# A change to a kernel

A Trainium2 kernel in raw Bass. Each change is traced through the code before it is run; then its result is given, and at the end why.

## The inputs

From the reference program:

~~~python
D_MODEL = 1024
BATCH = 1
SEQ = 512
DEPTH = 2
GRID_W = 64
CTX_LEN = 256
GDN_DK = 128
GDN_DV = 128
GDN_W = D_MODEL // 2
GDN_HEADS = GDN_W // GDN_DV
FNET_W = D_MODEL // 4
FNET_GROUPS = 4
FNET_GDIM = FNET_W // FNET_GROUPS
CONV_W = D_MODEL // 4
CONV_GROUPS = 4
MIX_W = GDN_W + FNET_W + CONV_W
SHORT_CONV = 3
CONV_K = 31
CHUNK = 64
QKV_OFF = 0
Z_OFF = 3 * GDN_W
A_OFF = Z_OFF + GDN_W
B_OFF = A_OFF + 2 * GDN_HEADS
F_OFF = B_OFF + 2 * GDN_HEADS
C_OFF = F_OFF + FNET_W
IN_W = C_OFF + 2 * CONV_W
PEER_HEADS = 8
PEER_NKEYS = 128
PEER_EXPERTS = PEER_NKEYS * PEER_NKEYS
PEER_TOPK = 16
PEER_DQ = 256
PEER_DH = PEER_DQ // 2
PEER_BLOCK = 128
EPS = 1e-6
NEG = -1e30
kernel_name = "hybrid_gdn_fnet_conformer_peer_dit"
_drawn_inputs = setup_inputs
def setup_inputs(seed: int = 0) -> dict:
    key = jax.random.key(seed)
    ks = jax.random.split(key, 24)
    D = D_MODEL
    nrm = lambda k, shape, s: jax.random.normal(k, shape, jnp.float32) * s
    dt = jnp.exp(jax.random.uniform(ks[11], (DEPTH, 2, GDN_HEADS), jnp.float32,
                                    math.log(1e-3), math.log(1e-1)))
    return {
        "x": nrm(ks[0], (BATCH, SEQ, D), 1.0),
        "c": nrm(ks[1], (BATCH, D), 1.0),
        "ctx": nrm(ks[2], (BATCH, CTX_LEN, D), 1.0),
        "c_ctx": nrm(ks[3], (D,), 1.0),
        "w_mod": nrm(ks[4], (DEPTH, D, 6 * D), 0.5 * D ** -0.5),
        "b_mod": nrm(ks[5], (DEPTH, 6 * D), 0.01),
        "norm1": 1.0 + nrm(ks[6], (DEPTH, D), 0.02),
        "norm2": 1.0 + nrm(ks[7], (DEPTH, D), 0.02),
        "w_in": nrm(ks[8], (DEPTH, D, IN_W), D ** -0.5),
        "conv_qkv": nrm(ks[9], (DEPTH, SHORT_CONV, 3 * GDN_W), SHORT_CONV ** -0.5),
        "a_log": jnp.log(jax.random.uniform(ks[10], (DEPTH, 2, GDN_HEADS), jnp.float32, 1.0, 16.0)),
        "dt_bias": dt + jnp.log(-jnp.expm1(-dt)),
        "gdn_norm": 1.0 + nrm(ks[12], (DEPTH, GDN_DV), 0.02),
        "dw_w": nrm(ks[13], (DEPTH, CONV_K, CONV_W), CONV_K ** -0.5),
        "dw_b": nrm(ks[14], (DEPTH, CONV_W), 0.02),
        "gn_w": 1.0 + nrm(ks[15], (DEPTH, CONV_W), 0.02),
        "gn_b": nrm(ks[16], (DEPTH, CONV_W), 0.02),
        "w_out": nrm(ks[17], (DEPTH, MIX_W, D), MIX_W ** -0.5),
        "peer_wq": nrm(ks[18], (DEPTH, D, PEER_HEADS * PEER_DQ), D ** -0.5),
        "peer_keys": nrm(ks[19], (DEPTH, PEER_HEADS, 2, PEER_NKEYS, PEER_DH), PEER_DH ** -0.5),
        "peer_u": nrm(ks[20], (DEPTH, PEER_EXPERTS, D), D ** -0.5),
        "peer_v": nrm(ks[21], (DEPTH, PEER_EXPERTS, D), 1.0),
        "final_norm": 1.0 + nrm(ks[22], (D,), 0.02),
    }
def setup_inputs(seed=0):
    import zlib
    import numpy as np
    out = dict(_drawn_inputs(seed))
    spreads = {}
    factors = {'c_ctx': 2.688,
     'gdn_norm': 3.255,
     'dw_b': 2.849,
     'gn_w': 3.179,
     'gn_b': 3.343,
     'final_norm': 2.821}
    for name, (base, spread) in spreads.items():
        noise = np.random.default_rng([zlib.crc32(name.encode()), seed]).standard_normal(out[name].shape)
        drawn = base * np.exp(spread * noise) if base else spread * noise
        out[name] = __import__('jax').numpy.asarray(drawn.astype(out[name].dtype))
    for name, factor in factors.items():
        out[name] = (out[name] * factor).astype(out[name].dtype)
    return out
~~~

## The kernel

This version passes the check below. Parts that the changes do not touch are left out, as marked.

~~~python
import concourse.bass as bass
from concourse import mybir
from contextlib import ExitStack, contextmanager
FP32 = mybir.dt.float32
U32 = mybir.dt.uint32
ALU = mybir.AluOpType
ACT = mybir.ActivationFunctionType
AXX = mybir.AxisListType.X
P = 128
D = 1024
KD = D // P
SEQ, CTX = 512, 256
# ... lines 13 to 27 left out
PH, NKEYS, TOPK = 8, 128, 16
HP = 2 * PH
SLOTS = PH * TOPK
# ... lines 31 to 44 left out
        at = CONSTS.index(name) * P
        return self.cst[:, at:at + P]
    def packed(self, name):
        at = PACKED_AT + PACKED.index(name) * 2 * CHUNK
        return self.cst[:, at:at + 2 * CHUNK].rearrange("p (d n) -> p d n", d=2)
    def c2(self, name):
        at = CONSTS.index(name) * P
# ... lines 52 to 87 left out
    at = r * MOD_COLS + j * MOD_N
    return kit.b_mod[L:L + 1, at:at + MOD_N]
def mod_store(kit, L, r, j):
    at = r * MOD_COLS + j * MOD_N
# ... lines 92 to 155 left out
        sc = sb("sc", [P, ns, D])
# ... lines 157 to 262 left out
        self.h, self.eid, self.gw = kit.hc[:, j % 2, :], kit.eid[:, j % 2, :], kit.gw[:, j % 2, :]
# ... lines 264 to 341 left out
def projection(nc, kit, L, first, hT, qkvT, zs, ab, fT, acc):
# ... lines 343 to 352 left out
    with ExitStack() as mem, phase(nc, kit, "w0", "w1", "w2", "wz_in", "proj_ready", "proj_read", "p_ready",
# ... lines 354 to 363 left out
        at = KD * ZA
# ... lines 365 to 378 left out
        with nc.Block() as block:
# ... lines 380 to 437 left out
            def _(act):
# ... lines 439 to 444 left out
                def silu(c):
                    act.wait_ge(y_ready, c + 1)
                    cols = slice(segments(c)[0][0], T)
# ... lines 448 to 485 left out
            def _(dve):
# ... lines 487 to 513 left out
                for c in range(NQKV):
# ... lines 515 to 519 left out
                    cols = slice(segments(c)[0][0], T)
# ... lines 521 to 554 left out
def projection_latents(nc, kit, L, h_d, hT, qkvT, zs, ab, fT, acc, held):
# ... lines 556 to 565 left out
    with ExitStack() as mem, phase(nc, kit, "w0", "w1", "w2", "wz_in", "proj_ready", "proj_read", "y_ready", "y_used",
# ... lines 567 to 578 left out
        at = KD * ZA
        aT, gT, pT, yT = (two(at + i * 2 * SEQ) for i in range(4))
        sq, root = aT, kit.arena[:, at + 2 * SEQ:at + 3 * SEQ]
        at = PL_SPREAD
# ... lines 583 to 587 left out
        with nc.Block() as block:
# ... lines 589 to 647 left out
            def _(act):
# ... lines 649 to 659 left out
                for c in range(NF):
# ... lines 661 to 664 left out
                    elif n < NQKV:
# ... lines 666 to 801 left out
        gate_c, gain, sc, sh = (kit.arena[:, (2 + i) * D:(3 + i) * D] for i in range(4))
        xb = kit.arena[:, 6 * D:8 * D].rearrange("p (i n) -> p i n", n=D)
        at = PL_FT + 4 * SEQ
# ... lines 805 to 1050 left out
def branches(nc, kit, L, first, fT, acc, mixT, ab, gate):
# ... lines 1052 to 1057 left out
    with ExitStack() as mem, phase(nc, kit, "rows_in", "e_alog", "arg_ready", "exp_ready", "dft_in", "mean_ready",
# ... lines 1059 to 1069 left out
        at = (RING + 1) * MOD_COLS if L == 0 else 0
# ... lines 1071 to 1076 left out
        cols = [(slice(s[0] - lo, s[0] + s[1] - lo), b, s[1]) for b, s in enumerate(segs)]
        every = slice(0, T - lo)
# ... lines 1079 to 1201 left out
def place(s, d):
    CC, NCH = CTX // CHUNK, T // CHUNK
    c = s if d == 0 else (CC - 1 - s if s < CC else NCH - 1 + CC - s)
    return c // 2, c % 2, slice(CHUNK * (c % 2), CHUNK * (c % 2 + 1))
def step_of(d, t, half):
    return next(s for s in range(T // CHUNK) if place(s, d)[0:2] == (t, half))
def gdn_tiles(nc, kit, L, first, hT, qkvT, gate, kt, us, wT, qkd, decs, dts):
# ... lines 1209 to 1212 left out
    with ExitStack() as mem, phase(
# ... lines 1214 to 1242 left out
        half_rows = [slice(C * c, C * (c + 1)) for c in range(2)]
        last_level = lambda t, d: 2 * NL * t + 2 * (NL - 1) + d + 1
        with nc.Block() as block:
            @block.tensor
            def _(pe):
                def turn_rows(t):
                    tok = slice(t * P, (t + 1) * P)
# ... lines 1250 to 1298 left out
                for t in range(NT):
                    for n in range(NL):
# ... lines 1301 to 1327 left out
                        if t + 1 < NT:
                            if n == 0:
                                turn_rows(t + 1)
                            elif n == 2:
# ... lines 1332 to 1347 left out
            def _(act):
# ... lines 1349 to 1381 left out
                for t in range(NT):
                    for n in range(NL):
# ... lines 1384 to 1387 left out
                        if t + 1 < NT:
                            if n == 0:
                                copy_rows(t + 1)
                            elif n == 2:
# ... lines 1392 to 1401 left out
            def _(dve):
# ... lines 1403 to 1428 left out
                for t in range(NT):
                    for n in range(NL):
# ... lines 1431 to 1438 left out
                        elif t + 1 < NT and n == 3:
# ... lines 1440 to 1446 left out
            def _(pool):
# ... lines 1448 to 1471 left out
                def block_of(t, n):
# ... lines 1473 to 1476 left out
                    elif n == 1:
                        if t:
                            pool.wait_ge(w_ready, 2 * NL * t)
                    elif n == 2:
# ... lines 1481 to 1503 left out
def gdn_scan(nc, kit, L, first, hT, qkvT, kt, us, wT, qkd, decs, dts, o):
# ... lines 1505 to 1515 left out
    with ExitStack() as mem, phase(nc, kit, "zeroed", "v_ready", "s_ready", "vo_ready", "vnew_ready", "os_ready",
# ... lines 1517 to 1535 left out
        def whole_output(eng, c):
            t, half = divmod(c, 2)
            R = slice(CHUNK * half, CHUNK * (half + 1))
            return eng.tensor_tensor(o[R, t], us[R, step_of(0, t, half)], us[R, step_of(1, t, half)], ALU.add)
        with nc.Block() as block:
            @block.sync
            def _(sp):
# ... lines 1543 to 1559 left out
                for n in range(MODS):
# ... lines 1561 to 1566 left out
                    elif n == 2 * KD - 1:
# ... lines 1568 to 1575 left out
            def _(pe):
# ... lines 1577 to 1583 left out
                for s in range(NCH):
# ... lines 1585 to 1592 left out
                    if s >= S0:
                        if s > S0:
                            pe.wait_ge(o_ready, s - S0)
                        for h in range(H):
                            for d, (t, half, R) in enumerate(at):
                                tok = slice(t * P + R.start, t * P + R.stop)
# ... lines 1599 to 1609 left out
                    last.then_inc(s_ready, 1)
                    if s >= S0:
                        for h in range(H):
                            for d, (t, half, R) in enumerate(at):
                                last = nc.tensor.matmul(bank(2)[R, h, :], qkd[R, t, d, h, :], vn[R, s % 2, h, :],
                                                        start=True, stop=True)
                        last.then_inc(os_ready, 1)
                    if 2 * s < MODS:
                        mod_product(2 * s + 1)
            @block.vector
            def _(dve):
                link = linker(dve, dve_step)
                def mod_add(r):
                    dve.wait_ge(mod_bias_in[r % 2], 32 * MOD_GROUPS * (r // 2 + 1))
                    dve.wait_ge(mod_prod, KD * (r + 1))
                    for j in range(MOD_GROUPS):
                        sums = row[32 * j:32 * j + 2, r % 2, :]
                        nc.vector.tensor_tensor(sums, sums, ps[32 * j:32 * j + 2, 6 + r % 2, :], ALU.add
                                                ).then_inc(mod_rows, 1)
                nc.vector.memset(S[:], 0.0).then_inc(zeroed, 1)
                for s in range(NCH):
                    dve.wait_ge(v_ready, s + 1)
                    if s >= S0 + 2:
                        dve.wait_ge(os_ready, s - 1 - S0)
                    nc.vector.tensor_tensor(vn[:, s % 2], us[:, s], bank(0), ALU.subtract).then_inc(vnew_ready, 1)
                    if s >= S0:
                        dve.wait_ge(vo_ready, s - S0 + 1)
                        link(nc.vector.tensor_tensor(part[:], bank(1), over(decs[:, s, 0, :]), ALU.mult))
                    dve.wait_ge(decayed, s + 1)
                    dve.wait_ge(s_ready, s + 1)
                    nc.vector.tensor_tensor(S[:].rearrange("p d h n -> p (d h n)"),
                                            Sd[:].rearrange("p d h n -> p (d h n)"),
                                            ps[:, 4:6, :].rearrange("p b n -> p (b n)"), ALU.add
                                            ).then_inc(state_ready, 1)
                    if s >= S0:
                        dve.wait_ge(os_ready, s - S0 + 1)
                        dve.wait_ge(vnew_ready, s + 1)
                        nc.vector.tensor_tensor(us[:, s], part[:], bank(2), ALU.add).then_inc(o_ready, 1)
                        for c in ready_at.get(s, [])[0:1] if s == NCH - 1 else ():
                            dve.wait_ge(o_ready, s - S0 + 1)
                            whole_output(nc.vector, c).then_inc(whole, 1)
                    if nxt and s in ADD_AT:
                        mod_add(ADD_AT.index(s))
            @block.scalar
            def _(act):
                for s in range(NCH):
                    if s >= 2:
                        act.wait_ge(s_ready, s - 1)
                    for d in range(2):
                        t, half, R = place(s, d)
                        for h in range(H):
                            last = nc.scalar.activation(tail[R, s % 2, h, :], kt[R, t, h, :], ACT.Copy,
                                                        scale=decs[R, s, 1, h:h + 1])
                    last.then_inc(tail_ready, 1)
            @block.gpsimd
            def _(pool):
                done = 0
                pool.wait_ge(zeroed, 1)
                for s in range(NCH + 1):
                    if s < NCH:
                        if s:
                            pool.wait_ge(state_ready, s)
                        if done:
                            pool.wait_ge(whole2, done)
                        nc.gpsimd.tensor_tensor(Sd[:], S[:], dts[:, s][:, :, :, None].to_broadcast([P, 2, H, P]),
                                                ALU.mult).then_inc(decayed, 1)
                    for c in ready_at.get(s - 1, [])[0 if s < NCH else 1:]:
                        pool.wait_ge(decayed, min(s + 1, NCH))
                        pool.wait_ge(o_ready, s - S0)
                        if done:
                            pool.wait_ge(whole2, done)
# ... lines 1681 to 1687 stand in the diff
    spare = qkvT[:, :, :].rearrange("p c n -> p (c n)")
    return {"eq": spare[:, 0:EQ_N], "s": spare[:, EQ_N:2 * D].rearrange("p (a n) -> p a n", a=4),
            "mod": spare[:, 2 * D:4 * D].rearrange("p (a n) -> p a n", a=2),
            "keysT": spare[:, 4 * D:6 * D].rearrange("p (h n) -> p h n", n=P)}
class Scoring:
    def __init__(self, nc, kit, L, before, sems, dve_step, bufs):
        self.nc, self.kit, self.L, self.before = nc, kit, L, before
        self.start = 2 * HEADS_AHEAD * before
        self.tops = self.softs = self.numbers = 0
        (self.ss_ready, self.ms_ready, self.root_ready, self.h_ready, self.h_turned, self.hT_ready, self.q_ready,
         self.q_copied, self.s_ready, self.s_copied, self.picked, self.top_ready, self.soft_ready, self.num_ready,
         self.eid_ready) = sems
        self.link = linker(nc.vector, dve_step)
        self.ss, self.hT, self.q_sb, self.s_sb, self.keysT = (bufs[n] for n in ("ss", "hT", "q", "s", "keysT"))
        self.sv, self.sif, self.fv, self.gn, self.gsum = (bufs[n] for n in ("sv", "sif", "fv", "gn", "gsum"))
        self.placef, self.eq, self.num, self.mod = (bufs[n] for n in ("placef", "eq", "num", "mod"))
        self.si, self.fi, self.place = (bufs[n] for n in ("si", "fi", "place"))
        self.gain, self.rest = self.eq[:, 0:D], self.eq[:, D:D + TOPK * TOPK]
        self.cand = self.eq[:, D + TOPK * TOPK:D + 2 * TOPK * TOPK]
        self.fi_flat = self.fi.rearrange("p h k -> p (h k)")
    def square(self, j, x):
        self.nc.scalar.activation(self.kit.hc[:, j % 2, :], x, ACT.Square, accum_out=self.ss[:, 0:1]
                                  ).then_inc(self.ss_ready, 1)
    def root(self, j):
        self.nc.scalar.wait_ge(self.ms_ready, j - self.before + 1)
        self.nc.scalar.activation(self.ss[:, 2:3], self.ss[:, 1:2], ACT.Sqrt).then_inc(self.root_ready, 1)
    def hT_copy(self, j):
        self.nc.scalar.wait_ge(self.h_turned, j - self.before + 1)
        self.nc.scalar.activation(self.hT.rearrange("p k n -> p (k n)"),
                                  self.kit.ps[:, 2:4, :].rearrange("p b n -> p (b n)"), ACT.Copy
                                  ).then_inc(self.hT_ready, 1)
    def query_copy(self, j, q):
        self.nc.scalar.wait_ge(self.q_ready, j * HP + q - self.start + 1)
        self.nc.scalar.activation(self.q_sb[:, q % 2, :], self.kit.ps[:, 4 + q % 2, 0:P], ACT.Copy
                                  ).then_inc(self.q_copied, 1)
    def scores_copy(self, j, q):
        n = j * HP + q - self.start
        self.nc.scalar.wait_ge(self.s_ready, n + 1)
        if n >= 4:
            self.nc.scalar.wait_ge(self.picked, n - 3)
        self.nc.scalar.activation(self.s_sb[:, q % 4, :], self.kit.ps[:, 6 + q % 2, 0:P], ACT.Copy
                                  ).then_inc(self.s_copied, 1)
    def exponentials(self, heads):
        self.tops += 1
        self.nc.scalar.wait_ge(self.top_ready, self.tops)
        self.nc.scalar.activation(self.gn[:, heads, :], self.gn[:, heads, :], ACT.Exp).then_inc(self.soft_ready, 1)
    def turn_h(self, j):
        self.nc.tensor.wait_ge(self.h_ready, j - self.before + 1)
        for i in range(KD):
            last = self.nc.tensor.transpose(self.kit.ps[:, 2 + i // 4, (i % 4) * P:(i % 4 + 1) * P],
                                            self.kit.hc[:, j % 2, i * P:(i + 1) * P], self.kit.c("ident"))
        last.then_inc(self.h_turned, 1)
    def query(self, j, q):
        n = j * HP + q - self.start
        if q == 0:
            self.nc.tensor.wait_ge(self.hT_ready, j - self.before + 1)
        if n >= 2:
            self.nc.tensor.wait_ge(self.q_copied, n - 1)
        for i in range(KD):
            last = self.nc.tensor.matmul(self.kit.ps[:, 4 + q % 2, 0:P], self.kit.wq[:, i, q * P:(q + 1) * P],
                                         self.hT[:, i, :], start=i == 0, stop=i == KD - 1)
        last.then_inc(self.q_ready, 1)
    def scores(self, j, q):
        n = j * HP + q - self.start
        self.nc.tensor.wait_ge(self.q_copied, n + 1)
        if n >= 2:
            self.nc.tensor.wait_ge(self.s_copied, n - 1)
        self.nc.tensor.matmul(self.kit.ps[:, 6 + q % 2, 0:P], self.q_sb[:, q % 2, :], self.keysT[:, q, :],
                              start=True, stop=True).then_inc(self.s_ready, 1)
    def norm(self, j):
        self.nc.vector.wait_ge(self.ss_ready, j - self.before + 1)
# ... lines 1759 to 1792 left out
    def less_max(self, heads):
        n = heads.stop - heads.start
        self.nc.vector.tensor_tensor(self.gn[:, heads, :], self.fv[:, heads, :],
                                     self.fv[:, heads, 0:1].to_broadcast([P, n, TOPK]), ALU.subtract
                                     ).then_inc(self.top_ready, 1)
    def softmax(self, j, heads):
        nc, link, n = self.nc, self.link, heads.stop - heads.start
        self.softs += 1
        nc.vector.wait_ge(self.soft_ready, self.softs)
        link(nc.vector.tensor_reduce(self.gsum[:, 0, heads], self.gn[:, heads, :], AXX, ALU.add))
        link(nc.vector.reciprocal(self.gsum[:, 1, heads], self.gsum[:, 0, heads]))
        link(nc.vector.tensor_tensor(self.kit.gw[:, j % 2, :].rearrange("p (h k) -> p h k", k=TOPK)[:, heads, :],
                                     self.gn[:, heads, :],
                                     self.gsum[:, 1, heads][:, :, None].to_broadcast([P, n, TOPK]), ALU.mult))
    def matches(self, parts):
        return self.gain[:, 0:SLOTS // parts * TOPK]
    def place_of(self, part, side, parts):
        nc, link, m = self.nc, self.link, SLOTS // parts
        n = slice(part * m, (part + 1) * m)
# ... lines 1812 to 1817 left out
    def key_there(self, part, side, parts):
        m = PH // parts
# ... lines 1820 to 1822 left out
    def key_number(self, part, side, parts):
        n = slice(part * SLOTS // parts, (part + 1) * SLOTS // parts)
        self.link(self.nc.vector.tensor_reduce(self.num[:, side, n],
                                               self.matches(parts).rearrange("p (a b) -> p a b", b=TOPK), AXX, ALU.add))
    def expert_number(self, j, part=0, parts=1):
        nc, num = self.nc, self.num
        n = slice(part * SLOTS // parts, (part + 1) * SLOTS // parts)
# ... lines 1830 to 1835 left out
def mix_out(nc, kit, L, tiles, o, mixT, qkvT, zs, z0, w, rows, e_in):
# ... lines 1837 to 1840 left out
    UNITS = 2 * HEADS_AHEAD
# ... lines 1842 to 1847 left out
    with ExitStack() as mem, phase(nc, kit, "gates_in", "x0", "x1", "sum_sq", "root_sq", "y_ready",
# ... lines 1849 to 1861 left out
        bufs = {**score_rows(qkvT),
                "hT": qkvT[:, :, :].rearrange("p c n -> p (c n)")[:, 8 * D:9 * D].rearrange("p (k n) -> p k n", k=KD),
                "q": sb("q", [P, 2, P])[:], "sv": sb("sv", [P, HP, TOPK])[:],
                "sif": sb("sif", [P, HP, TOPK])[:], "fv": sb("fv", [P, PH, TOPK])[:], "gn": sb("gn", [P, PH, TOPK])[:],
                "num": sb("num", [P, 2, SLOTS])[:], "placef": sb("placef", [P, SLOTS])[:], "ss": sb("ss", [P, 4])[:],
                "gsum": sb("gsum", [P, 2, PH])[:], "si": sb("si", [P, HP, TOPK], U32)[:],
                "fi": sb("fi", [P, PH, TOPK], U32)[:], "place": sb("place", [P, SLOTS], U32)[:]}
        sc = Scoring(nc, kit, L, 0, score_sems, dve_step, bufs)
# ... lines 1870 to 1881 left out
        def load_w(sp, half):
            cols = slice(half * 512, (half + 1) * 512)
            sp.dma_start(w[:, :, cols], kit.w_out[L, :, cols].rearrange("(k p) n -> p k n", p=P)
                         ).then_inc(w_in[half], 16)
        def load_wq(sp, part):
            cols = slice(part * 512, (part + 1) * 512)
            sp.dma_start(kit.wq[:, :, cols], kit.peer_wq[L, :, cols].rearrange("(k p) n -> p k n", p=P)
                         ).then_inc(wq_in[part], 16)
        with nc.Block() as block:
# ... lines 1891 to 1921 left out
            def _(pe):
# ... lines 1923 to 1930 left out
                def product(q):
# ... lines 1932 to 1936 left out
                    elif gated_for(q):
# ... lines 1938 to 1969 left out
            def _(act):
# ... lines 1971 to 2009 left out
                sc.exponentials(slice(0, HEADS_AHEAD))
            @block.vector
            def _(dve):
                def gained(i):
                    sc.link(nc.vector.tensor_tensor(zs[:, tiles[i] - z0, :].rearrange("p (h n) -> p h n", h=H),
                                                    zs[:, tiles[i] - z0, :].rearrange("p (h n) -> p h n", h=H),
                                                    gain[:, None, :].to_broadcast([P, H, P]), ALU.mult))
                def normed(i):
                    t = tiles[i]
                    dve.wait_ge(root_sq, i + 1)
                    sc.link(nc.vector.reciprocal(sq[:, i, 2, :], sq[:, i, 1, :]))
                    for h in range(H):
                        last = nc.vector.scalar_tensor_tensor(out=o[:, t, h, :], in0=o[:, t, h, :],
                                                              scalar=sq[:, i, 2, h:h + 1], in1=zs[:, t - z0, h * P:(h + 1) * P],
                                                              op0=ALU.mult, op1=ALU.mult)
                    last.then_inc(y_ready, 1)
                    dve.wait_ge(y_ready, i + 1)
                def add(q):
                    i, half = divmod(q, 2)
                    cols = slice(half * 512, (half + 1) * 512)
                    if half == 0:
                        dve.wait_ge(x_in[i % 2], 16 * (i // 2 + 1))
                        dve.wait_ge(gates_in, 16 + 16 * sum(i >= n for n in turns))
                    dve.wait_ge(prod_ready, q + 1)
                    if q >= 2:
                        dve.wait_ge(sum_ready, q - 1)
                    nc.vector.tensor_tensor(yb[:, half, :], ps[:, bank_of(q), :], gate_c[:, cols], ALU.mult
                                            ).then_inc(gated, 1)
                    dve.wait_ge(gated, q + 1)
                    nc.vector.tensor_tensor(xb[:, i % 2, cols], xb[:, i % 2, cols], yb[:, half, :], ALU.add
                                            ).then_inc(sum_ready, 1)
                gained(0)
                gained(1)
                gained(2)
                normed(0)
                gained(3)
                for i in range(1, EARLY):
                    normed(i)
                add(0)
                add(1)
                for i in range(EARLY, n_tiles):
                    gained(i)
                sc.norm(0)
                sc.modulate(0, xb[:, 0, :], mod_in, 32)
                for i in range(EARLY, n_tiles):
                    normed(i)
                for h in range(HEADS_AHEAD):
                    sc.pick(0, 2 * h)
                    sc.pick(0, 2 * h + 1)
                    sc.combine(h)
                    if h == HEADS_AHEAD - 1:
                        sc.less_max(slice(0, HEADS_AHEAD))
                    if h % 2:
                        for side in range(2):
                            sc.place_of(h // 2, side, PARTS)
                            sc.key_there(h // 2, side, PARTS)
                            sc.key_number(h // 2, side, PARTS)
                        sc.expert_number(0, h // 2, PARTS)
                    if 2 + h < HALVES:
                        add(2 + h)
                sc.softmax(0, slice(0, HEADS_AHEAD))
                for q in range(2 + HEADS_AHEAD, HALVES):
                    add(q)
            @block.gpsimd
            def _(pool):
                pool.wait_ge(sc.eid_ready, 1)
                pool.wait_ge(prod_ready, HALVES)
                for g in range(AHEAD):
                    nc.gpsimd.indirect_dma_start(
                        rows[g], None, kit.experts.rearrange("l e d -> (l e) d"),
                        bass.IndirectOffsetOnAxis(kit.eid[:, 0, g:g + 1], 0)).then_inc(e_in[g], 16)
def peer(nc, kit, L, tiles, here, qkvT, rows, e_in, room, held):
    N, M = len(tiles), here
    DIAGS = 3
    R_AT = 0
# ... lines 2085 to 2091 stand in the diff
    p_at = lambda j: q_at(j) + 2 * q_step(j) - 2
    c_at = lambda j: p_at(j) + q_step(j) + 2
    n_at = lambda j: [c_at(j) + 2 * q_step(j) * 3 + 1, c_at(j) + 2 * q_step(j) * 7 + 1]
    e_at = lambda j: n_at(j)[1] + 12
    late_pick = lambda n: LATE_AT + (n + 2) * LATE_STEP - 2
    late_part = lambda h: late_pick(2 * (h - HEADS_AHEAD) + 1) + 3
    late_numbers = PH // 2 - HEADS_AHEAD // 2
    stream = lambda j: int(tiles[j] >= NC)
    fresh = lambda j: j == 0 or stream(j) != stream(j - 1)
    loads = lambda j: j >= 1 and fresh(j)
    n_loads = lambda j: sum(loads(i) for i in range(j + 1))
    n_fresh = lambda j: sum(fresh(i) for i in range(j + 1))
    table = kit.experts.rearrange("l e d -> (l e) d")
    x_t = kit.x_d.rearrange("(t p) n -> t p n", p=P)
    names = (["dotted", "gelu_ready", "weighed", "diag_ready", "summed", "row_in", "mod_in", "xc_in", "gate_in",
                "y_gated", "x_ready", "x_saved",
                "last_in", "last_sum", "last_mean", "last_root", "y_ready", "dve_step",
                "n1_in", "n1_row", "n1_sum", "n1_mean", "n1_root", "n1_ready", "n1_turned", "n1_copied", "n1_stored"])
    with ExitStack() as mem, phase(nc, kit, *names, *SCORE_SEMS) as sems:
        (dotted, gelu_ready, weighed, diag_ready, summed, row_in, mod_in, xc_in, gate_in, y_gated, x_ready, x_saved, last_in, last_sum, last_mean, last_root, y_ready,
         dve_step, n1_in, n1_row, n1_sum, n1_mean, n1_root, n1_ready, n1_turned, n1_copied, n1_stored) = sems[0:27]
        sb = lambda n, s, t=FP32: mem.enter_context(nc.sbuf_tensor(f"pe{n}_{L}", s, t))
        kept = qkvT[:, :, :].rearrange("p c n -> p (c n)")[:, 6 * D:9 * D].rearrange("p (a n) -> p a n", a=3)
        hc, eid, gw = kit.hc, kit.eid, kit.gw
        xr, gate_c = kept[:, 0, :], kept[:, 1, :]
        dot_out, act_v = room[:, 0:D], sb("act", [P, 2, SLOTS])
        ge, ls = room[:, D:D + 4].rearrange("p (a n) -> p a n", a=2), room[:, D + 4:D + 8]
        diag = sb("diag", [P, DIAGS, P])
        bufs = {**score_rows(qkvT), "hT": kept[:, 2, :].rearrange("p (k n) -> p k n", k=KD),
                "q": sb("q", [P, 2, P])[:], "sv": sb("sv", [P, HP, TOPK])[:],
                "sif": sb("sif", [P, HP, TOPK])[:], "fv": sb("fv", [P, PH, TOPK])[:], "gn": sb("gn", [P, PH, TOPK])[:],
                "num": sb("num", [P, 2, SLOTS])[:], "placef": sb("placef", [P, SLOTS])[:], "ss": sb("ss", [P, 4])[:],
                "gsum": sb("gsum", [P, 2, PH])[:], "si": sb("si", [P, HP, TOPK], U32)[:],
                "fi": sb("fi", [P, PH, TOPK], U32)[:], "place": sb("place", [P, SLOTS], U32)[:]}
        mod = bufs["mod"]
        sc = Scoring(nc, kit, L, 1, sems[27:], dve_step, bufs)
        ps = kit.ps
        ident = kit.c("ident")
        final = L + 1 == DEPTH
        last_gain = sb("lg", [P, D]) if final else None
        ahead = 0 if final else sum(t >= NC for t in tiles[:M])
        n1 = None if final else sb("n1", [P, 2, D])
        normed = lambda i: 1 <= i <= ahead
        yr = bufs["hT"].rearrange("p k n -> p (k n)") if final else xr[:]
        unit_at = lambda k, at, step: (k - at) // step if k >= at and (k - at) % step == 0 else -1
        steps = lambda i: range(SLOTS if i < M else R_AT + 1)
        with nc.Block() as block:
            @block.sync
            def _(sp):
                def fetch(j):
                    if loads(j):
                        s = stream(j)
                        if j >= 2:
                            sp.wait_ge(sc.eid_ready, late_numbers + j - 1)
                        sp.dma_start(mod[:, 0, :], mod_row(kit, L, s, 4)).then_inc(mod_in, 16)
                        sp.dma_start(sc.gain, kit.norm2[L:L + 1, :].broadcast_to([P, D])).then_inc(mod_in, 16)
                        sp.dma_start(mod[:, 1, :], mod_row(kit, L, s, 3)).then_inc(mod_in, 16)
                    if j >= 2:
                        sp.wait_ge(sc.h_ready, j - 1)
                    sp.dma_start(xr[:], x_t[tiles[j]]).then_inc(row_in, 16)
                if ahead:
                    sp.dma_start(n1[:, 0, :], mod_row(kit, L + 1, 1, 1)).then_inc(n1_in, 16)
                    sp.dma_start(n1[:, 1, :], mod_row(kit, L + 1, 1, 0)).then_inc(n1_in, 16)
                    sp.dma_start(dot_out, kit.norm1[L + 1:L + 2, :].broadcast_to([P, D])).then_inc(n1_in, 16)
                if final:
                    sp.dma_start(last_gain[:], kit.final_norm.rearrange("(a n) -> a n", a=1).broadcast_to([P, D])
                                 ).then_inc(last_in, 16)
                for i in range(M + 1):
                    if i >= 1:
                        sp.wait_ge(x_ready, i)
                        if not final:
# ... lines 2163 to 2186 left out
            def _(pool):
                for g in range(AHEAD, SLOTS * M):
# ... lines 2189 to 2191 left out
                    elif j == 0 and k >= HEADS_AHEAD * TOPK and k % (2 * TOPK) == 0:
                        pool.wait_ge(sc.eid_ready, k // (2 * TOPK) - HEADS_AHEAD // 2 + 1)
# ... lines 2194 to 2203 left out
                        pool.wait_ge(summed, SLOTS * M - RING + g)
                    held.gather(g)
                for r in range(RING):
                    pool.wait_ge(e_in[r], 16 * ((SLOTS * M + RING - 1 - r) // RING))
            @block.vector
            def _(dve):
                def dot(g):
                    j, k = divmod(g, SLOTS)
                    dve.wait_ge(e_in[g % RING], 16 * (g // RING + 1))
                    if g:
                        dve.wait_ge(dotted, g)
                    nc.vector.tensor_tensor_reduce(out=dot_out if final else rows[g % RING][:, 0:D], in0=rows[g % RING][:, 0:D], in1=hc[:, j % 2, :],
                                                   scale=1.0, scalar=0.0, op0=ALU.mult, op1=ALU.add,
                                                   accum_out=act_v[:, j % 2, k:k + 1]).then_inc(dotted, 1)
                def residual(j):
                    dve.wait_ge(summed, SLOTS * (j + 1))
                    dve.wait_ge(xc_in, 16 * (j + 1))
                    dve.wait_ge(gate_in, 16 * n_fresh(j))
                    dve.wait_ge(dotted, min(SLOTS * (j + 1) + R_AT + 1, SLOTS * M))
                    if ahead and j >= 1:
                        dve.wait_ge(n1_turned, min(j, ahead))
                    elif ahead:
                        dve.wait_ge(n1_mean, 1)
                    nc.vector.tensor_tensor(dot_out, gate_c[:], ps[:, 0:2, :].rearrange("p b n -> p (b n)"),
                                            ALU.mult).then_inc(y_gated, 1)
                    dve.wait_ge(y_gated, j + 1)
                    if final and j:
                        dve.wait_ge(x_saved, 16 * j)
                    nc.vector.tensor_tensor(yr, xr[:], dot_out, ALU.add).then_inc(x_ready, 1)
                    dve.wait_ge(x_ready, j + 1)
                def last_mean_of(j):
                    dve.wait_ge(last_sum, j + 1)
                    nc.vector.tensor_scalar(ls[:, 1:2], ls[:, 0:1], 1.0 / D, EPS, ALU.mult, ALU.add
                                            ).then_inc(last_mean, 1)
                def last_scale(j):
                    dve.wait_ge(last_root, j + 1)
                    sc.link(nc.vector.reciprocal(ls[:, 3:4], ls[:, 2:3]))
                    dve.wait_ge(last_in, 16)
                    nc.vector.scalar_tensor_tensor(out=yr, in0=yr, scalar=ls[:, 3:4], in1=last_gain[:],
                                                   op0=ALU.mult, op1=ALU.mult).then_inc(y_ready, 1)
                def piece(j, k):
                    if k == h_at(j):
                        sc.norm(j)
                    elif k == h_at(j) + 2:
                        sc.modulate(j, xr[:], mod_in, 48 * n_loads(j) if loads(j) else 0)
                    q = unit_at(k, p_at(j), q_step(j))
                    if 0 <= q < HP:
                        sc.pick(j, q)
                    h = unit_at(k, c_at(j), 2 * q_step(j))
                    if 0 <= h < PH:
                        sc.combine(h)
                    for half in range(2):
                        side, at = divmod(k - n_at(j)[half], 6)
                        if 0 <= side < 2:
                            if at == 0:
                                sc.place_of(half, side, 2)
                            elif at == 2:
                                sc.key_there(half, side, 2)
                            elif at == 4:
                                sc.key_number(half, side, 2)
                    if k == n_at(j)[1]:
                        sc.less_max(slice(0, PH))
                    elif k == e_at(j) - 1:
                        sc.softmax(j, slice(0, PH))
                    elif k == e_at(j):
                        sc.expert_number(j)
                def late_piece(k):
                    n = unit_at(k, late_pick(0), LATE_STEP)
                    if 0 <= n < LATE:
                        sc.pick(0, 2 * HEADS_AHEAD + n)
                    for h in range(HEADS_AHEAD, PH):
                        at = k - late_part(h)
                        if at == -1:
                            sc.combine(h)
                            if h == PH - 1:
                                sc.less_max(slice(HEADS_AHEAD, PH))
                        elif h % 2 and 0 <= at < 6:
                            step = (sc.place_of, sc.key_there, sc.key_number)[at % 3]
                            step(h // 2, at // 3, 4)
                            if at == 5:
                                sc.expert_number(0, h // 2, 4)
                    if k == late_part(PH - 1) + 6:
                        sc.softmax(0, slice(HEADS_AHEAD, PH))
                def next_gain():
                    dve.wait_ge(n1_in, 48)
                    nc.vector.scalar_tensor_tensor(out=n1[:, 0, :], in0=n1[:, 0, :], scalar=1.0, in1=dot_out,
                                                   op0=ALU.add, op1=ALU.mult).then_inc(n1_mean, 1)
                def next_mean(i):
                    dve.wait_ge(n1_sum, i)
                    nc.vector.tensor_scalar(ls[:, 1:2], ls[:, 0:1], 1.0 / D, EPS, ALU.mult, ALU.add
                                            ).then_inc(n1_mean, 1)
                def next_row(i):
                    dve.wait_ge(n1_root, i)
                    sc.link(nc.vector.reciprocal(ls[:, 3:4], ls[:, 2:3]))
                    sc.link(nc.vector.scalar_tensor_tensor(out=dot_out, in0=xr[:], scalar=ls[:, 3:4], in1=n1[:, 0, :],
                                                           op0=ALU.mult, op1=ALU.mult))
                    nc.vector.tensor_tensor(dot_out, dot_out, n1[:, 1, :], ALU.add).then_inc(n1_ready, 1)
                for i in range(M + 1):
                    for k in steps(i):
                        g = i * SLOTS + k
                        if i < M:
                            dot(g)
                        if ahead and (i, k) == (0, 2):
                            next_gain()
                        elif normed(i) and k == A_AT + 3:
                            next_mean(i)
                        elif normed(i) and k == A_AT + 6:
                            next_row(i)
                        if i == 0:
                            late_piece(k)
                        if i < M and i + 1 < N:
                            piece(i + 1, k)
                        if k == R_AT and i >= 1:
                            residual(i - 1)
                        if final and i >= 1 and k == F_AT + 2:
                            last_mean_of(i - 1)
                        elif final and i >= 1 and k == F_AT + 4:
                            last_scale(i - 1)
                if final:
                    last_mean_of(M - 1)
                    last_scale(M - 1)
            @block.scalar
            def _(act):
                def coefficients(g):
                    j, k = divmod(g, SLOTS)
                    act.wait_ge(dotted, g + 1)
                    nc.scalar.activation(ge[:, g % 2, 0:1], act_v[:, j % 2, k:k + 1], ACT.Gelu_apprx_tanh
                                         ).then_inc(gelu_ready, 1)
                    act.wait_ge(gelu_ready, g + 1)
                    nc.scalar.activation(ge[:, g % 2, 1:2], ge[:, g % 2, 0:1], ACT.Copy,
                                         scale=gw[:, j % 2, k:k + 1]).then_inc(weighed, 1)
                    act.wait_ge(weighed, g + 1)
                    if g >= DIAGS:
                        act.wait_ge(summed, g - DIAGS + 1)
                    nc.scalar.activation(diag[:, g % DIAGS, :], ident, ACT.Copy, scale=ge[:, g % 2, 1:2]
                                         ).then_inc(diag_ready, 1)
                def piece(j, k):
                    if k == h_at(j):
                        act.wait_ge(row_in, 16 * j)
                        if j >= 2:
                            act.wait_ge(dotted, (j - 1) * SLOTS)
                            act.wait_ge(sc.h_turned, j - 1)
                        sc.square(j, xr[:])
                        sc.root(j)
                    elif k == h_at(j) + 6:
                        if final and j >= 2:
                            act.wait_ge(x_saved, 16 * (j - 1))
                        if normed(j - 2):
                            act.wait_ge(n1_stored, 16 * (j - 2))
                        sc.hT_copy(j)
                    q = unit_at(k, q_at(j), q_step(j))
                    if 0 <= q < HP:
                        sc.query_copy(j, q)
                    if 1 <= q <= HP:
                        sc.scores_copy(j, q - 1)
                    if k == n_at(j)[1] + 2:
                        sc.exponentials(slice(0, PH))
                def late_piece(k):
                    n = unit_at(k, LATE_AT, LATE_STEP)
                    if 0 <= n < LATE:
                        sc.query_copy(0, 2 * HEADS_AHEAD + n)
                    if 1 <= n <= LATE:
                        sc.scores_copy(0, 2 * HEADS_AHEAD + n - 1)
                    if k == late_part(PH - 1) + 1:
                        sc.exponentials(slice(HEADS_AHEAD, PH))
                def last_square(j):
                    act.wait_ge(x_ready, j + 1)
                    if j:
                        act.wait_ge(last_mean, j)
                    nc.scalar.activation(hc[:, j % 2, :], yr, ACT.Square, accum_out=ls[:, 0:1]).then_inc(last_sum, 1)
                def last_root_of(j):
                    act.wait_ge(last_mean, j + 1)
                    nc.scalar.activation(ls[:, 2:3], ls[:, 1:2], ACT.Sqrt).then_inc(last_root, 1)
                def next_square(i):
                    act.wait_ge(n1_row, 16 * i)
                    nc.scalar.activation(dot_out, xr[:], ACT.Square, accum_out=ls[:, 0:1]).then_inc(n1_sum, 1)
                def next_root(i):
                    act.wait_ge(n1_mean, i + 1)
                    nc.scalar.activation(ls[:, 2:3], ls[:, 1:2], ACT.Sqrt).then_inc(n1_root, 1)
                def next_copy(i):
                    act.wait_ge(n1_turned, i)
                    nc.scalar.activation(sc.hT.rearrange("p k n -> p (k n)"), ps[:, 2:4, :].rearrange("p b n -> p (b n)"),
                                         ACT.Copy).then_inc(n1_copied, 1)
                for i in range(M):
                    for k in range(SLOTS):
                        coefficients(i * SLOTS + k)
                        if normed(i) and k == A_AT:
                            next_square(i)
                        elif normed(i) and k == A_AT + 4:
                            next_root(i)
                        elif normed(i) and k == A_TURN + 2:
                            next_copy(i)
                        if final and i >= 1 and k == F_AT:
                            last_square(i - 1)
                        elif final and i >= 1 and k == F_AT + 3:
                            last_root_of(i - 1)
                        if i == 0:
                            late_piece(k)
                        if i + 1 < N:
                            piece(i + 1, k)
                if final:
                    last_square(M - 1)
                    last_root_of(M - 1)
            @block.tensor
            def _(pe):
                def add_slot(g):
                    j, k = divmod(g, SLOTS)
                    if k == 0 and j:
                        pe.wait_ge(y_gated, j)
                    pe.wait_ge(diag_ready, g + 1)
                    for half in range(2):
                        last = nc.tensor.matmul(ps[:, half, :], diag[:, g % DIAGS, :],
                                                rows[g % RING][:, D + half * 512:D + (half + 1) * 512],
                                                start=k == 0, stop=k == SLOTS - 1)
                    last.then_inc(summed, 1)
                def piece(j, k):
                    if k == h_at(j) + 4:
                        if normed(j - 2):
                            pe.wait_ge(n1_copied, j - 2)
                        sc.turn_h(j)
                    q = unit_at(k, q_at(j), q_step(j))
                    if 0 <= q < HP:
                        sc.query(j, q)
                    if 1 <= q <= HP:
                        sc.scores(j, q - 1)
                def late_piece(k):
                    n = unit_at(k, LATE_AT, LATE_STEP)
                    if 0 <= n < LATE:
                        sc.query(0, 2 * HEADS_AHEAD + n)
                    if 1 <= n <= LATE:
                        sc.scores(0, 2 * HEADS_AHEAD + n - 1)
                def next_turn(i):
                    pe.wait_ge(n1_ready, i)
                    for c in range(KD):
                        last = nc.tensor.transpose(ps[:, 2 + c // 4, (c % 4) * P:(c % 4 + 1) * P],
                                                   dot_out[:, c * P:(c + 1) * P], ident)
                    last.then_inc(n1_turned, 1)
                for i in range(M + 1):
                    for k in steps(i):
# ... lines 2443 to 2471 left out
        kit.gw = sb("gw", [P, 2, SLOTS])
# ... lines 2473 to 2586 left out
~~~

## The check

Each version is built for the chip and then run in the instruction-level simulator with its race detector on. The run must end, and the outputs must be finite and agree with the reference within bounds. A version can fail by a data race, a semaphore race, a deadlock, NaN or inf, wrong values, a read of memory that it has not written, or a refusal by the build. The simulator fills memory that was never written with NaN and refuses most reads of bytes that still belong to an earlier tile. The race detector takes semaphore waits and drains, with what follows from them, as order. Queue order serves between TensorE's matmuls and transposes, except in the row-tile case below; on another engine it does not order a compute instruction's write after an earlier compute instruction's read, whatever the distance. It also counts as data races, when nothing orders them, two engines on one PSUM bank and 32-partition quadrant, reads included; two matmuls from different row tiles of one tiling mode into one bank and quadrant; and two Pool instructions in which different Q7 cores both read or both write the same 16 partitions, the cores being counted from each operand's start partition. A wait on an engine's compute instruction covers its earlier compute instructions. Most reads of SBUF or PSUM bytes last written under another tensor's name are refused, padding included.

## Change 1, to the kernel above

~~~diff
--- before.py
+++ after.py
@@ -1681,7 +1681,7 @@
                         whole_output(nc.gpsimd, c).then_inc(whole2, 1)
                         done += 1
 EQ_N = D + 2 * TOPK * TOPK
-HEADS_AHEAD = 4
+HEADS_AHEAD = 2
 SCORE_SEMS = ["ss_ready", "ms_ready", "root_ready", "h_ready", "h_turned", "hT_ready", "q_ready", "q_copied", "s_ready",
               "s_copied", "picked", "top_ready", "soft_ready", "num_ready", "eid_ready"]
 def score_rows(qkvT):
@@ -2085,7 +2085,7 @@
     F_AT = 2
     A_AT, A_TURN = 30, 106
     LATE = HP - 2 * HEADS_AHEAD
-    LATE_AT, LATE_STEP = 2, 4
+    LATE_AT, LATE_STEP = 2, 3
     q_step = lambda j: LATE_STEP if j == 1 else 5
     q_at = lambda j: LATE_AT + LATE * LATE_STEP if j == 1 else 20
     h_at = lambda j: q_at(j) - 9 if j == 1 else 8
~~~

### Trace

1. Hunk one sets `HEADS_AHEAD` from 4 to 2. It touches `Scoring.start`, the mix_out head loop and its closing `softmax`, peer's `LATE`, `late_part`, `late_numbers`, the pool wait on `eid_ready`, and the head slices of `kit.gw`. Hunk two sets `LATE_STEP` from 4 to 3. It touches `q_step(1)`, `q_at(1)`, `h_at(1)`, `late_pick` and all later places of tile 1.

2. Numbers after the change. `LATE` = 16 - 4 = 12. PE units sit at k = 2+3n. `late_pick(n)` = 3n+6, so 6, 9, ..., 39. `late_part(h)` = 6(h-2)+12, so 12, 18, 24, 30, 36, 42 for h = 2..7. Combines come at 11, 17, 23, 29, 35, 41. Numbering of the pairs runs at 18..23, 30..35 and 42..47. The late `softmax` sits at 48. For tile 1: `h_at` 29, `q_at` 38, `p_at` 42, `c_at` 47, `n_at` [66, 90], `e_at` 102.

3. Does `Scoring.start` still match the first late unit? It is 2·2·1 = 4, and the first late query is q = 4, so n = 0. The last, q = 15, gives n = 11, and tile 1's q = 0 gives 16 - 4 = 12. The counts run on without a gap.

4. Can picks wait for ever at the shorter step? `pick` of unit n is at DVE k = 3n+6. Its scores are issued by PE at 3(n+1)+2 = 3n+5 and copied by ACT at the same k. ACT's `dotted` wait there needs dot 3n+5, which DVE issues first. `scores_copy` asks for `picked` n-3, and that pick was due at 3n-3. No cycle shows.

5. Are gather indices ready? The pool waits at k = 32, 64, 96 for `eid_ready` ≥ k//32 - 1 + 1, so 1, 2, 3. The `expert_number` calls finish at DVE k = 23, 35, 47, each before the slots they serve. `late_numbers` is 4 - 1 = 3, so a `fetch(j)` with `loads(j)` and j ≥ 2 asks for 3 + j - 1. `AHEAD` is unprinted, but `rows[g]` holds 2·D floats, 8 KiB a partition; more than 32 of those exceeds SBUF, so the early gathers stay inside the numbered 32 slots.

6. Do late work and tile 1 collide in the scoring buffers? `pick(1, 0)` at 42 begins with unit 0, while the numbering at 42..47 concerns heads 6 and 7. Late `less_max` at 41 precedes tile 1's first combine at 47. Late `softmax` at 48 reads `gn` long before tile 1's `less_max` at 90. Combine 3 at 65 precedes `n_at` 66, and combine 7 at 89 precedes 90. These places close by vector program order with the printed links.

7. Who writes `gw` before it is used? mix_out now ends with `sc.softmax(0, slice(0, HEADS_AHEAD))`, filling only columns 0..31 of `gw[:, 0, :]`. Columns 32..127 come from `sc.softmax(0, slice(HEADS_AHEAD, PH))` at k = 48. The reader is ACT's `coefficients(g)`: `scale=gw[:, j % 2, k:k + 1]`, and its waits are `dotted` ≥ g+1 and `gelu_ready` ≥ g+1. Before the change the columns due late began at 64 and the softmax was at 39 + 6 = 45. Now the first one is needed at k = 32, sixteen slots too early.

8. Could another wait hold ACT back until the softmax? At k = 32, `dotted` ≥ 33 comes from dot(32), issued before DVE's work for k = 48. The softmax itself waits on `soft_ready`, raised by `exponentials` at ACT k = late_part(7)+1 = 43. `coefficients(43)` precedes that call in ACT's stream. So slots 32..43 are read before the softmax can even start, on every schedule. In the first layer, tile 0, no printed write has filled column 32: `kit.gw` is fresh and only tile 0 has been scored.

9. What follows later on the same bytes? Reads of 44..47 are after the `exponentials` in ACT's stream, and `coefficients(48)` needs only dot(48), which precedes the softmax in the same trip. Reads near there lack an order against the softmax write, so a data race is present too, but later. An unwritten scale is NaN, goes into `ge`, `diag` and the PSUM sum, so NaN follows as well.

10. The hidden parts of mix_out (`gated_for`, `PARTS`) are not judged. Ranked by time, the certain read of unwritten `gw` column 32 is met first; the NaN in its products and the race near slot 48 come after it. The forecast is failure by a read of memory never written.

Verdict before the run: it reads memory that it has not written, or goes out of bounds (chance of passing: 3 in 100).

### Result

The version read memory that it had not written, or went out of bounds.

~~~text
RuntimeError: Attempt to read data for sbuf tensor gw (id: 13) accessed memory that's uninitialized
~~~

## Trying a fix

Step 7 found this fault: the message's tensor `gw` is `kit.gw`, whose column 32 is read at k = 32 before the late `softmax` at k = 48. The weights need finishing pair by pair, as the expert numbers are, which keeps both changed constants.

~~~diff
--- before.py
+++ after.py
@@ -2276,6 +2276,6 @@
                         if at == -1:
                             sc.combine(h)
-                            if h == PH - 1:
-                                sc.less_max(slice(HEADS_AHEAD, PH))
+                            if h % 2:
+                                sc.less_max(slice(h - 1, h + 1))
                         elif h % 2 and 0 <= at < 6:
                             step = (sc.place_of, sc.key_there, sc.key_number)[at % 3]
@@ -2283,6 +2283,7 @@
                             if at == 5:
                                 sc.expert_number(0, h // 2, 4)
-                    if k == late_part(PH - 1) + 6:
-                        sc.softmax(0, slice(HEADS_AHEAD, PH))
+                    for h in range(HEADS_AHEAD + 1, PH, 2):
+                        if k == late_part(h) + 6:
+                            sc.softmax(0, slice(h - 1, h + 1))
                 def next_gain():
                     dve.wait_ge(n1_in, 48)
@@ -2365,6 +2366,7 @@
                     if 1 <= n <= LATE:
                         sc.scores_copy(0, 2 * HEADS_AHEAD + n - 1)
-                    if k == late_part(PH - 1) + 1:
-                        sc.exponentials(slice(HEADS_AHEAD, PH))
+                    for h in range(HEADS_AHEAD + 1, PH, 2):
+                        if k == late_part(h) + 1:
+                            sc.exponentials(slice(h - 1, h + 1))
                 def last_square(j):
                     act.wait_ge(x_ready, j + 1)
~~~

The three late softmaxes fall at k = 24, 36 and 48, before slots 32, 64 and 96, and each slot's `dotted` wait covers them. Exponentials at 19, 31 and 43 follow `less_max` at 17, 29 and 41, so the counts of `top_ready` and `soft_ready` pair up without a cycle. No buffer grows. The remaining risk is a left-out line that counts on a single late softmax or on four heads ahead. Chance of passing: 85 in 100.

The patched version passed the check.

The passing run confirms that splitting the late weights cures the fault in the simulator, with both changed constants kept; the patched version was not run on a chip. "The weights need finishing pair by pair" is too strong: heads 4 to 7 could share the softmax at 48, before slot 64. The price is two more calls each of `less_max`, `exponentials` and `softmax`.

## Why change 1 failed

The rule is that data must be written before it is read, and it comes from the code and the message. Before the change, mix_out filled columns 0 to 63 of `kit.gw[:, 0, :]`, and the single late softmax stood at 39 + 6 = 45, before slot 64. That order protected the read through its `dotted` wait, since the scalar engine has no wait of its own for the weights. A chip would use as weights whatever these columns of `kit.gw` held, in slots 32 to 43 at least, so it is harmed too (not run).

The trace in hindsight. Steps 7 and 8 decided it, and their cause is the one reported. A false step: step 4, "that pick was due at 3n-3". The wait for `picked` at n-3 is met by unit n-4, if each pick counts once (its body is left out), and that unit is due at 3(n-4)+6 = 3n-6; the conclusion stands. Step 9's race near slot 48 is absent from the patched version, where the softmax at 48 writes columns 96 to 127, read from slot 96. Its NaN was never reached, since the read was refused first. The passing run settles the doubts of steps 3 to 6 as far as the simulator goes. Step 5 rested on the unprinted `AHEAD`, bounded by SBUF size.

To carry over. When a change prepares fewer items ahead, compute for each remaining group the trip at which its last producing step runs and the trip at which its first item is read; a single finishing step for the whole remainder may come after the first read.
